# Opening normalisation and weight-split schedule across ScalarE, VectorE and GpSimd, plus lighter chaining in the routing step

A Trainium2 kernel in raw Bass, reviewed for correctness before it was run.

## The reference

~~~python
import jax, jax.numpy as jnp
from jax import lax
import numpy as np
D_MODEL = 1024
BATCH = 1
SEQ = 512
DEPTH = 2
DEC_BATCH = 8
DEC_SEQ = 1
PAST_LEN = 4096
PAGE_SIZE = 128
N_EVEN = (DEPTH + 1) // 2
N_ODD = DEPTH // 2
D_POOL = D_MODEL // 2
POOL_WINDOWS = (2, 4, 8, 16)
N_POOL_GROUPS = len(POOL_WINDOWS)
POOL_GROUP_DIM = D_POOL // N_POOL_GROUPS
POOL_HIST = max(POOL_WINDOWS) - 1
D_CONV = D_MODEL // 2
CONV_WIDTH = 3
CONV_HIST = CONV_WIDTH - 1
D_IN_EVEN = D_POOL + 3 * D_CONV
D_SGU = D_MODEL
CHUNK = 128
N_SGU_HEADS = 8
SGU_HEAD_DIM = D_SGU // N_SGU_HEADS
N_GROUPS = 4
EXPERTS_PER_GROUP = 4
N_EXPERTS = N_GROUPS * EXPERTS_PER_GROUP
TOP_K = 2
D_EXPERT = 512
EPS = 1e-6
kernel_name = "hybrid_pool_conv_sgu_hmoe_step"
def rmsnorm(x, g):
    xf = x.astype(jnp.float32)
    xf = xf * lax.rsqrt(jnp.mean(xf * xf, axis=-1, keepdims=True) + EPS)
    return (xf * g.astype(jnp.float32)).astype(x.dtype)
def pool_mixer(u, hist, w_pool, pool_scale):
    B, L, _ = u.shape
    ext = u if hist is None else jnp.concatenate([hist.astype(u.dtype), u], axis=1)
    n_prev = ext.shape[1] - L
    cs = jnp.cumsum(ext.astype(jnp.float32), axis=1)
    cs = jnp.pad(cs, ((0, 0), (1, 0), (0, 0)))
    hi = jnp.arange(n_prev + 1, n_prev + L + 1)
    cs_hi = cs[:, hi]
    outs = []
    for g, w in enumerate(POOL_WINDOWS):
        sl = slice(g * POOL_GROUP_DIM, (g + 1) * POOL_GROUP_DIM)
        lo = jnp.maximum(hi - w, 0)
        cnt = (hi - lo).astype(jnp.float32)[None, :, None]
        mean = (cs_hi[:, :, sl] - cs[:, lo, sl]) / cnt
        outs.append(mean - u[:, :, sl].astype(jnp.float32))
    d = jnp.concatenate(outs, axis=-1).astype(u.dtype).reshape(B, L, N_POOL_GROUPS, POOL_GROUP_DIM)
    y = jnp.einsum('blgc,gcd->blgd', d, w_pool).reshape(B, L, D_POOL)
    return y * pool_scale, ext[:, -POOL_HIST:]
def conv_mixer(b_gate, c_gate, x_b, hist, conv_w):
    z = c_gate * x_b
    L = z.shape[1]
    ext = jnp.concatenate([hist.astype(z.dtype), z], axis=1)
    y = conv_w[0] * ext[:, 0:L]
    for k in range(1, CONV_WIDTH):
        y = y + conv_w[k] * ext[:, k:k + L]
    return b_gate * y, ext[:, -CONV_HIST:]
def even_mixer(h, hist_pool, hist_conv, w_in, w_pool, pool_scale, conv_w, w_out):
    p = h @ w_in
    u_a = p[..., :D_POOL]
    b_g = p[..., D_POOL:D_POOL + D_CONV]
    c_g = p[..., D_POOL + D_CONV:D_POOL + 2 * D_CONV]
    x_b = p[..., D_POOL + 2 * D_CONV:]
    y_a, new_pool = pool_mixer(u_a, hist_pool, w_pool, pool_scale)
    y_b, new_conv = conv_mixer(b_g, c_g, x_b, hist_conv, conv_w)
    y = jnp.concatenate([y_a, y_b], axis=-1) @ w_out
    return y, new_pool, new_conv
def sgu_mixer(h, w_in, g_v, w_s, b_s, w_out):
    p = jax.nn.gelu(h @ w_in)
    u = p[..., :D_SGU]
    v = rmsnorm(p[..., D_SGU:], g_v)
    B, L, _ = v.shape
    c = min(L, CHUNK)
    n = L // c
    mask = jnp.tril(jnp.ones((c, c), dtype=w_s.dtype))
    w = w_s[:, :c, :c] * mask
    vh = v.reshape(B, n, c, N_SGU_HEADS, SGU_HEAD_DIM)
    mixed = jnp.einsum('hts,bnshd->bnthd', w, vh) + b_s[:, :c].T[None, None, :, :, None]
    y = (u * mixed.reshape(B, L, D_SGU)) @ w_out
    return y, v[:, -c:]
def hier_moe(h, w_rg, b_rg, w_re, b_re, w1, w3, w2):
    B, L, D = h.shape
    t = h.reshape(B * L, D)
    tf = t.astype(jnp.float32)
    pg = jax.nn.softmax(tf @ w_rg.astype(jnp.float32) + b_rg.astype(jnp.float32), axis=-1)
    pg_top, gi = lax.top_k(pg, 1)
    le = (tf @ w_re.astype(jnp.float32) + b_re.astype(jnp.float32)).reshape(-1, N_GROUPS, EXPERTS_PER_GROUP)
    le_sel = jnp.take_along_axis(le, gi[:, :, None], axis=1)[:, 0]
    pe = jax.nn.softmax(le_sel, axis=-1)
    pe_top, ei = lax.top_k(pe, TOP_K)
    pe_top = pe_top / jnp.sum(pe_top, axis=-1, keepdims=True)
    w_tok = pg_top * pe_top
    e_glob = gi * EXPERTS_PER_GROUP + ei
    gate = jnp.sum(jax.nn.one_hot(e_glob, N_EXPERTS, dtype=jnp.float32) * w_tok[..., None], axis=1)
    hid = jax.nn.silu(jnp.einsum('td,edf->tef', t, w1)) * jnp.einsum('td,edf->tef', t, w3)
    hid = hid * gate.astype(t.dtype)[:, :, None]
    y = jnp.einsum('tef,efd->td', hid, w2)
    return y.reshape(B, L, D)
def setup_inputs(seed: int = 0) -> dict:
    key = jax.random.key(seed)
    ks = jax.random.split(key, 24)
    f32 = jnp.float32
    def nrm(k, shape, scale):
        return jax.random.normal(k, shape, f32) * scale
    return {
        "x_prompt": nrm(ks[0], (BATCH, SEQ, D_MODEL), 1.0),
        "x_sample": nrm(ks[1], (DEC_BATCH, DEC_SEQ, D_MODEL), 1.0),
        "state_pool": nrm(ks[2], (N_EVEN, DEC_BATCH, POOL_HIST, D_POOL), 1.0),
        "state_conv": nrm(ks[3], (N_EVEN, DEC_BATCH, CONV_HIST, D_CONV), 1.0),
        "norm_mix": 1.0 + nrm(ks[4], (DEPTH, D_MODEL), 0.05),
        "w_in_even": nrm(ks[5], (N_EVEN, D_MODEL, D_IN_EVEN), D_MODEL ** -0.5),
        "w_pool": nrm(ks[6], (N_EVEN, N_POOL_GROUPS, POOL_GROUP_DIM, POOL_GROUP_DIM), POOL_GROUP_DIM ** -0.5),
        "pool_scale": 1.0 + nrm(ks[7], (N_EVEN, D_POOL), 0.1),
        "conv_w": nrm(ks[8], (N_EVEN, CONV_WIDTH, D_CONV), CONV_WIDTH ** -0.5),
        "w_out_even": nrm(ks[9], (N_EVEN, D_POOL + D_CONV, D_MODEL), (D_POOL + D_CONV) ** -0.5),
        "w_in_odd": nrm(ks[10], (N_ODD, D_MODEL, 2 * D_SGU), D_MODEL ** -0.5),
        "sgu_norm": 1.0 + nrm(ks[11], (N_ODD, D_SGU), 0.05),
        "w_sgu": nrm(ks[12], (N_ODD, N_SGU_HEADS, CHUNK, CHUNK), CHUNK ** -0.5),
        "b_sgu": 1.0 + nrm(ks[13], (N_ODD, N_SGU_HEADS, CHUNK), 0.1),
        "w_out_odd": nrm(ks[14], (N_ODD, D_SGU, D_MODEL), D_SGU ** -0.5),
        "norm_ffn": 1.0 + nrm(ks[15], (DEPTH, D_MODEL), 0.05),
        "w_router_group": nrm(ks[16], (DEPTH, D_MODEL, N_GROUPS), D_MODEL ** -0.5),
        "b_router_group": nrm(ks[17], (DEPTH, N_GROUPS), 0.01),
        "w_router_expert": nrm(ks[18], (DEPTH, D_MODEL, N_EXPERTS), D_MODEL ** -0.5),
        "b_router_expert": nrm(ks[19], (DEPTH, N_EXPERTS), 0.01),
        "w_gate": nrm(ks[20], (DEPTH, N_EXPERTS, D_MODEL, D_EXPERT), D_MODEL ** -0.5),
        "w_up": nrm(ks[21], (DEPTH, N_EXPERTS, D_MODEL, D_EXPERT), D_MODEL ** -0.5),
        "w_down": nrm(ks[22], (DEPTH, N_EXPERTS, D_EXPERT, D_MODEL), D_EXPERT ** -0.5),
        "norm_final": 1.0 + nrm(ks[23], (D_MODEL,), 0.05),
    }
def reference(x_prompt, x_sample, state_pool, state_conv, norm_mix, w_in_even, w_pool, pool_scale,
              conv_w, w_out_even, w_in_odd, sgu_norm, w_sgu, b_sgu, w_out_odd, norm_ffn,
              w_router_group, b_router_group, w_router_expert, b_router_expert,
              w_gate, w_up, w_down, norm_final):
    def run(x, pool_hists, conv_hists):
        new_pool, new_conv, new_v = [], [], []
        for i in range(DEPTH):
            j = i // 2
            h = rmsnorm(x, norm_mix[i])
            if i % 2 == 0:
                y, np_, nc_ = even_mixer(h, pool_hists[j], conv_hists[j], w_in_even[j], w_pool[j],
                                         pool_scale[j], conv_w[j], w_out_even[j])
                new_pool.append(np_)
                new_conv.append(nc_)
            else:
                y, nv_ = sgu_mixer(h, w_in_odd[j], sgu_norm[j], w_sgu[j], b_sgu[j], w_out_odd[j])
                new_v.append(nv_)
            x = x + y
            x = x + hier_moe(rmsnorm(x, norm_ffn[i]), w_router_group[i], b_router_group[i],
                             w_router_expert[i], b_router_expert[i], w_gate[i], w_up[i], w_down[i])
        return rmsnorm(x, norm_final), jnp.stack(new_pool), jnp.stack(new_conv), jnp.stack(new_v)
    zero_conv = jnp.zeros((BATCH, CONV_HIST, D_CONV), x_prompt.dtype)
    y_prompt, pool_p, conv_p, v_p = run(x_prompt, [None] * N_EVEN, [zero_conv] * N_EVEN)
    y_sample, pool_s, conv_s, v_s = run(x_sample, [state_pool[j] for j in range(N_EVEN)],
                                        [state_conv[j] for j in range(N_EVEN)])
    return (y_prompt, y_sample, pool_p, pool_s, conv_p, conv_s, v_p, v_s)
_drawn_inputs = setup_inputs
def setup_inputs(seed=0):
    import zlib
    import numpy as np
    out = dict(_drawn_inputs(seed))
    spreads = {}
    factors = {'b_router_group': 6.733, 'b_router_expert': 4.366}
    for name, (base, spread) in spreads.items():
        noise = np.random.default_rng([zlib.crc32(name.encode()), seed]).standard_normal(out[name].shape)
        drawn = base * np.exp(spread * noise) if base else spread * noise
        out[name] = __import__('jax').numpy.asarray(drawn.astype(out[name].dtype))
    for name, factor in factors.items():
        out[name] = (out[name] * factor).astype(out[name].dtype)
    return out
~~~

## The kernel before

This version passed the check below.

Parts that the change does not touch are left out, as marked.

~~~python
from contextlib import ExitStack
import concourse.bass as bass
from concourse import mybir
F32 = mybir.dt.float32
F32R = mybir.dt.float32r
BF16 = mybir.dt.bfloat16
I32 = mybir.dt.int32
U32 = mybir.dt.uint32
ALU = mybir.AluOpType
ACT = mybir.ActivationFunctionType
AX_X = mybir.AxisListType.X
P = 128
D = 1024
SEQ = 512
NS = 8
T = SEQ + NS
PARTS = [(0, 2 * P), (2 * P, T)]
NT = 5
ROWS = [P, P, P, P, NS]
KC = D // P
NG, EPG = 4, 4
NE = NG * EPG
DE = 512
FC = DE // P
PH, CH = 15, 2
WINDOWS = (2, 4, 8, 16)
NH = 8
EPS = 1e-6
MAX_OVER = 8
MAX_BLOCKS = NE + MAX_OVER
TABLE = MAX_BLOCKS + 2
BIG = -3.0e38
def need(eng, sem, count):
    if isinstance(count, int) and count <= 0:
        return
    eng.wait_ge(sem, count)
class Chain:
    def __init__(self, eng, sem):
        self.eng, self.sem, self.n = eng, sem, 0
    def __call__(self, ins):
        self.n += 1
        ins.then_inc(self.sem, 1)
        self.eng.wait_ge(self.sem, self.n)
def trunk(nc, x_prompt, x_sample, state_pool, state_conv, norm_mix, w_in_even, w_pool, pool_scale,
          conv_w, w_out_even, w_in_odd, sgu_norm, w_sgu, b_sgu, w_out_odd, norm_ffn, w_rg, b_rg,
          w_re, b_re, w_gate, w_up, w_down, norm_final, y_prompt, y_sample, pool_p, pool_s,
          conv_p, conv_s, v_p, v_s):
    with ExitStack() as ctx:
        def sb(name, shape, dt=F32):
            return ctx.enter_context(nc.sbuf_tensor(name, shape, dt))
        def sb_split(name, shape):
            offset = (nc.sbuf_base + 31) // 32 * 32
            full = sb(name, shape)
            return full, nc.alloc_sbuf_tensor_at(name + "_r", shape, F32R, offset=offset)
        def sem(name):
            return ctx.enter_context(nc.semaphore(name))
        def dram(name, shape):
            return nc.dram_tensor(name, shape, F32, kind="Internal").ap()
        xrows = dram("xrows", (T, D))
        yrows = dram("yrows", (MAX_BLOCKS * P, D))
        wpair = [[sb_split(f"wbuf_{k}{p}", [P, KC * T if (k, p) == ("gate", 1) else 4096])
                  for p in range(2)] for k in ("gate", "up", "down")]
        wbuf = [[full for full, _ in pair] for pair in wpair]
        wbuf_r = [[rounded for _, rounded in pair] for pair in wpair]
        x = sb("x", [P, NT, D])
        arena_a, arena_a_r = sb_split("arena_a", [P, 16 * T])
        arena_b, arena_b_r = sb_split("arena_b", [P, KC * T])
# ... lines 68 to 77 left out
        NV = 9
        vecT = sb("vecT", [P, KC, NV])
        wr = sb("wr", [P, 2, KC, NG + NE])
        br = sb("br", [P, 2, NG + NE])
        per_layer = sb("per_layer", [P, 4 * P + 4 * NS * (PH + CH)])
        wpool_sb = per_layer[:, 0:512].rearrange("p (g d) -> p g d", g=4)
# ... lines 84 to 90 left out
        rs = sb("rs", [P, 5, NT])
        lg = sb("lg", [P, NT, NG + NE])
        lg2 = sb("lg2", [P, NT * 5, 4])
        eq = sb("eq", [P, NT * 5, 4])
        oh = sb("oh", [P, 2, NT, 5, 4])
        goh = sb("goh", [P, NT, NG])
        best = sb("best", [P, 3, NT * 5])
        ex = sb("ex", [P, NT, 2 * NG])
        ex2 = sb("ex2", [P, NT, NG])
        r1 = sb("r1", [P, 5, NT])
        sel = sb("sel", [P, 2, NT, NE])
        prod = sb("prod", [P, 2, NT, NE])
        rows = sb("rows", [P, NT, NE])
# ... lines 104 to 122 left out
        thr2 = sb("thr2", [P, 4])
        valid = sb("valid", [P, NT])
        table_f = sb("table_f", [P, 2 * TABLE + 1])
        table = sb("table", [P, 2 * TABLE + 1], I32)
# ... lines 127 to 162 left out
        ps = ctx.enter_context(nc.psum_tensor("ps", [P, 8, 512], F32))
# ... lines 164 to 205 left out
        QUARTERS = [[2, 3, 0, 1], [2, 3, 0, 1]]
# ... lines 207 to 212 left out
        OUT_ORDER = [[0, 4, 1, 5, 2, 6, 3, 7], list(range(KC))]
        POOL_AFTER, POOL_BANK = [26, 28, 29, 31], [6, 4, 6, 4]
        PRODUCTS = ([(0, m, t) for t in range(2) for m in range(4)]
# ... lines 216 to 230 left out
        experts = [[expert_view(w, l) for w in (w_gate, w_up, w_down)] for l in range(2)]
        def load_pairs(eng):
            return NE // 2 + eng.value_load(table[0:1, 2 * TABLE:2 * TABLE + 1], min_val=0,
                                            max_val=MAX_OVER // 2)
        def run_blocks(eng, l, body):
            eng.wait_ge(table_ok, l + 1)
            pairs = load_pairs(eng)
            for b in range(3):
# ... lines 239 to 247 left out
        def small_loads(sp):
# ... lines 249 to 252 left out
            for l in range(2):
                sp.dma_start(wr[:, l, :, 0:NG], w_rg[l].rearrange("(c p) e -> p c e", p=P)).then_inc(ld_small, 16)
                sp.dma_start(wr[:, l, :, NG:], w_re[l].rearrange("(c p) e -> p c e", p=P)).then_inc(ld_small, 16)
            sp.dma_start(br[:, :, 0:NG], b_rg.partition_broadcast(P)).then_inc(ld_small, 16)
            sp.dma_start(br[:, :, NG:], b_re.partition_broadcast(P)).then_inc(ld_small, 16)
            sp.dma_start(w00[:, :], w_sgu[0, :, 0, 0:1].rearrange("h a -> (h a)").partition_broadcast(NS),
                          allow_slow_non_contiguous=True).then_inc(ld_small, 16)
        @block.sync
        def _(sp):
# ... lines 262 to 289 left out
            def experts_of(l):
# ... lines 291 to 308 left out
                with sp.Fori(1, pairs) as i:
                    for par in range(2):
                        b = 2 * i + par
                        e = sp.value_load(table[0:1, bass.ds(b, 1)], min_val=0, max_val=NE - 1)
                        for k, used in enumerate(("h1_mm", "h3_mm", "y_mm")):
                            sp.wait_ge(m[used], b - 1)
                            load_weights(l, k, par, experts[l][k][bass.ds(e, 1)].rearrange(
                                "a p c n -> (a p) c n"))
                return pairs
            projections(0, w_in_even, w_out_even)
            pairs = experts_of(0)
# ... lines 320 to 330 left out
        def _(pool):
# ... lines 332 to 336 left out
            pool.affine_select(out=before_b[:, :], in_=ones[:, :], compare_op=ALU.is_gt, fill=0.0,
                               base=0, pattern=[[1, P]], channel_multiplier=-1)
            pool.memset(ones_b[:, :], 1.0)
            pool.memset(zero16[:, :], 0.0)
            pool.affine_select(out=upto[:, :], in_=ones[:, :], compare_op=ALU.is_ge, fill=0.0,
                               base=0, pattern=[[1, P]], channel_multiplier=-1)
            flt = dict(allow_small_or_imprecise_dtypes=True)
            pool.memset(eps[:, :], EPS)
            pool.memset(ss[:, :, :], 1.0)
            pool.memset(lg[:, :, :], 0.0)
            pool.iota(pri[:, :], [[-1, 4]], base=4, channel_multiplier=0, **flt)
            pool.iota(eidx[:, :], [[1, NE]], base=0, channel_multiplier=0, **flt)
            pool.iota(jidx[:, :], [[1, MAX_OVER]], base=0, channel_multiplier=0, **flt)
            pool.iota(thr[:, :], [[P, 4]], base=P, channel_multiplier=0, **flt)
            pool.iota(count1[:, :], [[1, P]], base=1, channel_multiplier=0, **flt)
            pool.iota(tok_id[:, :, 0], [[0, NT]], base=0, channel_multiplier=1, **flt)
            pool.iota(tok_id[:, :, 1], [[P, NT]], base=0, channel_multiplier=0, **flt)
            pool.iota(thr2[:, :], [[2, 4]], base=0, channel_multiplier=0, **flt)
            pool.memset(valid[:, :], 1.0)
            step(pool.memset(table_f[:, :], 0.0))
            step(pool.affine_select(out=valid[:, NT - 1:NT], in_=ones[:, 0:1], compare_op=ALU.is_gt,
                                    fill=0.0, base=NS, pattern=[[0, 1]], channel_multiplier=-1))
            pool.sem_inc(consts, 1)
            pool.wait_ge(ld_in[0][0], 16)
            for m in range(4):
                pool.tensor_copy(chunk_hi[:, m, :, :], chunk_of(quarter_buf[0], m)).then_inc(w_hi_first, 1)
            pool.wait_ge(tr_done, NT)
            step(pool.memset(zeros, 0.0))
            for k in range(NE, MAX_BLOCKS):
                pool.dma_start(yrows[k * P:(k + 1) * P, :].rearrange("p (h d) -> p h d", h=2),
                               zeros.unsqueeze(1).to_broadcast([P, 2, 512])).then_inc(tails, 16)
            pool.dma_start(pool_s[0, :, 0:PH - 1, :], state_pool[0, :, 1:PH, :]).then_inc(state_st, 16)
            pool.dma_start(conv_s[0, :, 0:1, :], state_conv[0, :, 1:2, :]).then_inc(state_st, 16)
            for l in range(2):
                m = moe[l]
                if l == 1:
                    pool.dma_start(g_sgu, sgu_norm[0].partition_broadcast(P)).then_inc(ld_g[0], 16)
                    pool.wait_ge(vt_done, NT)
                    pool.dma_start(b_bc.rearrange("p h t -> p (h t)"),
                                   b_sgu[0].rearrange("h t -> (h t)").partition_broadcast(P)
                                   ).then_inc(ld_g[1], 16)
                def gather_rows(b, par):
                    pool.wait_ge(m["ids"], b + 1)
                    if not isinstance(b, int):
                        pool.sem_inc(m["turn"], 1)
                    pool.indirect_dma_start(
                        out=xg[par], out_offset=None, in_=xrows[:, :],
                        in_offset=bass.IndirectOffsetOnAxis(ap=ids[:, par:par + 1], axis=0)
                    ).then_inc(m["ld_x"][par], 16)
# ... lines 386 to 390 left out
                def body(b, par, i, last):
                    if not last:
                        pool.wait_ge(m["xT_mm"], b + 1)
                        gather_rows(b + 2, par)
                    if isinstance(b, int) and b == 0:
                        return
                    pool.wait_ge(m["y_d"], b)
                    pool.wait_ge(m["y_a"], b)
# ... lines 399 to 420 left out
                if l == 0:
                    for j in range(NT):
                        pool.wait_ge(tile_hi, NT + j + 1)
                        pool.tensor_tensor(hT_lo[:, :, tok(j)], hT[:, :, tok(j)], hT_hi[:, :, tok(j)].bitcast(F32),
                                           ALU.subtract).then_inc(tile_lo, 1)
        @block.tensor
        def _(pe):
            def transpose_tile(ph, j, src, first_bank):
                for c in range(KC):
                    last = pe.transpose(ps[:, first_bank + c // 4, (c % 4) * P:(c % 4) * P + ROWS[j]],
                                        src[0:ROWS[j], c * P:(c + 1) * P], ident[0:ROWS[j], 0:ROWS[j]])
                return last
            def normed_tile(ph, j):
                n = NT * ph + j
# ... lines 435 to 462 left out
            def project_in(l, extra):
                for j in range(NT - 1):
                    normed_tile(2 * l, j)
                if l == 0:
                    pe.wait_ge(vec_e, 2)
                product(l, 0)
                normed_tile(2 * l, NT - 1)
# ... lines 470 to 598 left out
            def extra0(n):
# ... lines 600 to 622 left out
                if n in POOL_AFTER:
                    g = POOL_AFTER.index(n)
                    if g == 0:
                        pe.wait_ge(ld_small, 16 * 8)
                        pe.wait_ge(vec_e, 4)
                    if g == 1:
                        pe.wait_ge(ost_e, 2)
# ... lines 630 to 679 left out
        def _(act):
# ... lines 681 to 685 left out
            def root(ph, j, src):
# ... lines 687 to 690 left out
                act.activation(rt[r, ph, j:j + 1], ss[r, ph, j:j + 1], ACT.Sqrt, bias=eps[r, :], scale=1.0 / D
                               ).then_inc(rt_done, 1)
            def evacuate(ph, j, dst):
                n = NT * ph + j
                row = (0, 2, 1, 3)[ph]
# ... lines 696 to 700 left out
                last.then_inc(ev_a, 1)
            def hi_tile(l, j):
                ph = 2 * l
                act.wait_ge(ev_d, NT * ph + j + 1)
                act.wait_ge(ev_a, NT * ph + j + 1)
                act.copy(hT_hi[:, :, tok(j)], hT[:, :, tok(j)]).then_inc(tile_hi, 1)
            def hi_chunk(l, c):
                q, m = c // 4, c % 4
                act.wait_ge(ld_in[l][q], 16)
                act.copy(chunk_hi[:, m, :, :], chunk_of(quarter_buf[q], m)).then_inc(w_hi, 1)
            def hi_piece(l, h, p):
                act.wait_ge(ld_out[l][h], 16)
# ... lines 713 to 723 left out
            def take_projection(l, func):
                for n, (q, m, part) in enumerate(PRODUCTS):
                    t0, t1 = PARTS[part]
                    act.wait_ge(mm_done, 32 * l + n + 1)
                    if l == 0 and n == 16:
                        act.wait_ge(vec_e, 4)
                    act.activation(pT[:, 4 * QUARTERS[l][q] + m, t0:t1], ps[:, n % 4, 0:t1 - t0],
                                   func).then_inc(mm_free, 1)
                    for c in range(4, 16):
                        if n == after_products(c):
                            hi_chunk(l, c)
                    if n >= 25 and n % 2:
                        hi_piece(l, 0, m)
                        hi_piece(l, 1, m)
                    if l == 0 and n == 22:
                        act.wait_ge(ost_t, 1)
                        act.copy(ost_z, ps[0:CH + NS, 4, :]).then_inc(ost_e, 1)
                    if l == 0 and n == 26:
                        act.wait_ge(ost_t, 2)
                        act.copy(ost_u, ps[0:PH + NS, 5, :]).then_inc(ost_e, 1)
                    if l == 0 and n in POOL_AFTER:
                        pooled(POOL_AFTER.index(n))
                    if l == 0 and n in (26, 28, 30):
                        convolved_hi((n - 26) // 2)
                    if l == 1 and n >= 20 and n % 2 == 0 and (n - 20) // 2 < NT:
                        v_square((n - 20) // 2)
                        if n == 28:
# ... lines 751 to 761 left out
            def experts_blocks(l):
# ... lines 763 to 777 left out
                    act.copy(down_hi, wbuf[2][par][:, :]).then_inc(m["dn_hi"], 1)
                act.wait_ge(xs_st, 16 * NT * (l + 1))
                rows_T(0)
                def body(b, par, i, last):
                    if not (isinstance(b, int) and b == 0):
                        hi_down(b - 1, 1 - par, (b + 1) // 2 if isinstance(b, int) else i)
                    act.wait_ge(m["h1_mm"], b + 1)
                    need(act, m["hid"], b)
                    act.activation(act_g, ps[:, 0, :], ACT.Silu).then_inc(m["silu"], 1)
                    if not last:
                        act.wait_ge(m["h3_mm"], b + 1)
                        rows_T(b + 1)
                    if not (isinstance(b, int) and b == 0):
                        result(b - 1, 1 - par, (b - 1) // 2 if isinstance(b, int) else i - 1)
                pairs = run_blocks(act, l, body)
                result(2 * pairs - 1, 1, pairs - 1)
            tables = Chain(act, table_in)
            def fetch_root_table():
                tables(act.activation(root_eps[:, :], eps[:, :], ACT.Sqrt))
            act.wait_ge(consts, 1)
            fetch_root_table()
            for j in range(NT):
                act.wait_ge(ld_x[j], 16)
                root(0, j, x[0:ROWS[j], j, :])
                if j == 1:
                    act.wait_ge(vec_e, 2)
                if j >= 1:
                    evacuate(0, j - 1, hT)
                    hi_tile(0, j - 1)
            evacuate(0, NT - 1, hT)
            hi_tile(0, NT - 1)
            for l in range(2):
                take_projection(l, ACT.Copy if l == 0 else ACT.Gelu_apprx_tanh)
                if l == 0:
                    convolved_hi(3)
                    act.wait_ge(ost_e, 2)
                    act.dma_start(conv_p[0, 0], ost_z[0:CH, :]).then_inc(out_st, 16)
                    act.dma_start(conv_s[0, :, CH - 1, :], ost_z[CH:CH + NS, :]).then_inc(out_st, 16)
                    act.dma_start(pool_p[0, 0], ost_u[0:PH, :]).then_inc(out_st, 16)
                    act.dma_start(pool_s[0, :, PH - 1, :], ost_u[PH:PH + NS, :]).then_inc(out_st, 16)
                else:
                    for j in range(NT):
                        act.wait_ge(mix_done, j + 1)
                        act.copy(hT_lo[:, :, tok(j)], pT[:, 0:8, tok(j)]).then_inc(p_hi, 1)
                    act.wait_ge(vn_done, NT)
                    act.dma_start(v_p[0, 0], xs[:, 3, :]).then_inc(out_st, 16)
                    act.dma_start(v_s[0].rearrange("b s d -> (b s) d"), xs[0:NS, 4, :]).then_inc(out_st, 16)
                ph = 2 * l + 1
                fetch_root_table()
                for j in range(NT):
                    act.wait_ge(x_upd, NT * l + j + 1)
                    root(ph, j, x[0:ROWS[j], j, :])
                    if j >= 1:
                        evacuate(ph, j - 1, rT)
                evacuate(ph, NT - 1, rT)
                exponentials(l)
                experts_blocks(l)
                if l == 0:
                    fetch_root_table()
                    for c in range(4):
                        hi_chunk(1, c)
                    for j in range(NT):
                        act.wait_ge(y_add, 2 * (j + 1))
                        root(2, j, x[0:ROWS[j], j, :])
                        if j >= 1:
                            evacuate(2, j - 1, hT)
                            hi_tile(1, j - 1)
                    evacuate(2, NT - 1, hT)
                    hi_tile(1, NT - 1)
            fetch_root_table()
            for j in range(NT):
# ... lines 849 to 855 left out
        def _(dve):
# ... lines 857 to 865 left out
            def gain(row, n):
                return vecT[:, 0:4, row:row + 1].to_broadcast([P, 4, n])
            def evacuate(ph, j, dst):
                n = NT * ph + j
                row = (0, 2, 1, 3)[ph]
                dve.wait_ge(tr_done, n + 1)
                src = ps[:, 4 + 2 * (j % 2), :].rearrange("p (c t) -> p c t", c=4)[:, :, 0:ROWS[j]]
                dve.tensor_tensor(dst[:, 0:4, tok(j)], src, gain(row, ROWS[j]), ALU.mult).then_inc(ev_d, 1)
            def bc(ap, shape):
                return ap.to_broadcast(shape)
            def first_best(src, top, onehot):
                s = [P, 5 * NT, 4]
                step(dve.tensor_reduce(top, src, AX_X, ALU.max))
                step(dve.tensor_tensor(eq[:, :, :], src, bc(top.unsqueeze(2), s), ALU.is_equal))
                step(dve.tensor_tensor(eq[:, :, :], eq[:, :, :], bc(pri[:, :].unsqueeze(1), s), ALU.mult))
                step(dve.tensor_reduce(best[:, 2, :], eq[:, :, :], AX_X, ALU.max))
                step(dve.tensor_tensor(onehot, eq[:, :, :], bc(best[:, 2, :].unsqueeze(2), s), ALU.is_equal))
            def one_hot(l, b, par, e=None):
                m = moe[l]
                need(dve, m["id_mm"], b - 1)
                s = [P, NT, P]
                if e is None:
                    e, first = b, 0.0
                else:
                    first = table_f[:, bass.ds(TABLE + b, 1)]
                dve.scalar_tensor_tensor(out=onehot[:, par, :, :], in0=bc(rank1[:, :, bass.ds(e, 1)], s),
                                         scalar=first, in1=bc(count1[:, :].unsqueeze(1), s),
                                         op0=ALU.subtract, op1=ALU.is_equal).then_inc(m["onehot"], 1)
            def token_numbers(l, b, par):
                m = moe[l]
                dve.wait_ge(m["id_mm"], b + 1)
                need(dve, m["xT_mm"], b - 1)
                dve.tensor_reduce(ids_f[:, par:par + 1], ps[:, 7, 4 * par:4 * par + 2], AX_X, ALU.add
                                  ).then_inc(m["ids_f"], 1)
                dve.wait_ge(m["ids_f"], b + 1)
                dve.tensor_copy(ids[:, par:par + 1], ids_f[:, par:par + 1]).then_inc(m["ids"], 1)
            def rows_T(l, b):
                m = moe[l]
                need(dve, m["xT_mm"], b + 1)
                src = ps[:, 5, :].rearrange("p (c s) -> p c s", c=4)
                dve.tensor_tensor(xgT[:, 0:4, :], src, gain(2 + l, P), ALU.mult).then_inc(m["xT_d"], 1)
            def route(l):
                s16 = [P, NT, NG, EPG]
                flat = [oh[:, k, :, :, :].rearrange("p t a j -> p (t a) j") for k in range(2)]
                first_best(lg[:, :, :].rearrange("p t (a j) -> p (t a) j", j=4), best[:, 0, :], flat[0])
                step(dve.tensor_tensor(goh[:, :, :], oh[:, 0, :, 0, :],
                                       bc(valid[:, :].unsqueeze(2), [P, NT, NG]), ALU.mult))
                step(dve.scalar_tensor_tensor(out=lg2[:, :, :], in0=flat[0], scalar=BIG,
                                              in1=lg[:, :, :].rearrange("p t (a j) -> p (t a) j", j=4),
                                              op0=ALU.mult, op1=ALU.add))
                first_best(lg2[:, :, :], best[:, 1, :], flat[1])
                for k in range(2):
                    step(dve.tensor_tensor(sel[:, k, :, :].rearrange("p t (g j) -> p t g j", g=NG),
                                           bc(goh[:, :, :].unsqueeze(3), s16), oh[:, k, :, 1:5, :], ALU.mult))
                dve.tensor_tensor(pairs_b[:, :, :], sel[:, 0, :, :], sel[:, 1, :, :], ALU.add).then_inc(rank_in, 1)
                tops = [best[:, k, :].rearrange("p (t a) -> p t a", t=NT) for k in range(2)]
                step(dve.tensor_tensor(ex[:, :, 0:NG], lg[:, :, 0:NG], bc(tops[0][:, :, 0:1], [P, NT, NG]),
                                       ALU.subtract))
                dve.tensor_tensor(ex[:, :, NG:], tops[1][:, :, 1:5], tops[0][:, :, 1:5], ALU.subtract
                                  ).then_inc(ex_in, 1)
                ov, ocs, oex, big, dlt = (c16[:, k, :] for k in range(5))
                dve.wait_ge(rank_mm, l + 1)
                cnt = ps[:, 5, 0:NE]
                rank = ps[:, 4, 0:NT * NE].rearrange("p (t e) -> p t e", t=NT)
                sE = [P, NT, NE]
                s2 = [P, 2, NT, NE]
                step(dve.scalar_tensor_tensor(out=rank1[:, :, :], in0=rank, scalar=1.0, in1=pairs_b[:, :, :],
                                              op0=ALU.add, op1=ALU.mult))
                th = over[:, 0:4, :].rearrange("p a e -> p (a e)").rearrange("p (e a) -> p e a", e=NE)
                step(dve.tensor_tensor(th, bc(cnt.unsqueeze(2), [P, NE, 4]),
                                       bc(thr[:, :].unsqueeze(1), [P, NE, 4]), ALU.is_gt))
                one_hot(l, 0, 0)
                one_hot(l, 1, 1)
                token_numbers(l, 0, 0)
                token_numbers(l, 1, 1)
                one_hot(l, 2, 0)
                step(dve.tensor_reduce(ov, th, AX_X, ALU.add))
                step(dve.tensor_tensor_scan(ocs, ov, zero16[:, :], 0.0, ALU.add, ALU.add))
                step(dve.tensor_tensor(oex, ocs, ov, ALU.subtract))
                sO = [P, MAX_OVER, NE]
                jb = bc(jidx[:, :].unsqueeze(2), sO)
                step(dve.tensor_tensor(over[:, :, :], bc(oex.unsqueeze(1), sO), jb, ALU.is_le))
                step(dve.tensor_tensor(over2[:, :, :], bc(ocs.unsqueeze(1), sO), jb, ALU.is_gt))
                step(dve.tensor_tensor(over[:, :, :], over[:, :, :], over2[:, :, :], ALU.mult))
                step(dve.tensor_tensor(over2[:, :, :], over[:, :, :], bc(eidx[:, :].unsqueeze(1), sO), ALU.mult))
                step(dve.tensor_reduce(table_f[:, NE:NE + MAX_OVER], over2[:, :, :], AX_X, ALU.add))
                step(dve.tensor_tensor(over2[:, :, :], over[:, :, :], bc(oex.unsqueeze(1), sO), ALU.mult))
                step(dve.tensor_reduce(o8[:, 0, :], over2[:, :, :], AX_X, ALU.add))
                step(dve.tensor_reduce(o8[:, 1, :], over[:, :, :], AX_X, ALU.add))
# ... lines 955 to 957 left out
                step(dve.tensor_scalar(table_f[:, TABLE + NE:TABLE + MAX_BLOCKS], o8[:, 3, :], float(P), None,
                                       ALU.mult))
                step(dve.tensor_tensor(o8[:, 0, 0:4], bc(ocs[:, NE - 1:NE], [P, 4]), thr2[:, :], ALU.is_gt))
                step(dve.tensor_reduce(table_f[:, 2 * TABLE:], o8[:, 0, 0:4], AX_X, ALU.add))
                step(dve.tensor_copy(table_f[:, 0:NE], eidx[:, :]))
# ... lines 963 to 968 left out
                step(dve.tensor_scalar(yr, rank1[:, :, :], float(P), None, ALU.is_le))
                step(dve.tensor_tensor(yr, yr, bc(dlt.unsqueeze(1), sE), ALU.mult))
                step(dve.scalar_tensor_tensor(out=yr, in0=rank1[:, :, :], scalar=-1.0, in1=yr, op0=ALU.add,
                                              op1=ALU.add))
                step(dve.tensor_tensor(yr, yr, bc(big.unsqueeze(1), sE), ALU.add))
                step(dve.tensor_tensor(prod[:, :, :, :], sel[:, :, :, :], bc(yr.unsqueeze(1), s2), ALU.mult))
                step(dve.tensor_reduce(slots_f[:, :, :], prod[:, :, :, :], AX_X, ALU.add))
                dve.tensor_copy(slots[:, :, :], slots_f[:, :, :]).then_inc(slots_ok, 1)
                dve.wait_ge(ex_out, l + 1)
                total, top, e2, both, share = (r1[:, k, :] for k in range(5))
                step(dve.tensor_reduce(total, ex[:, :, 0:NG], AX_X, ALU.add))
                step(dve.reciprocal(top, total))
                step(dve.tensor_tensor(ex2[:, :, :], ex[:, :, NG:], goh[:, :, :], ALU.mult))
                step(dve.tensor_reduce(e2, ex2[:, :, :], AX_X, ALU.add))
                step(dve.tensor_scalar(both, e2, 1.0, None, ALU.add))
# ... lines 984 to 986 left out
            def experts_blocks(l):
                m = moe[l]
                def hidden_T(b, split=True):
                    dve.wait_ge(m["hT_mm"], b + 1)
                    need(dve, m["y_mm"], b)
                    if not split:
                        dve.tensor_copy(hidT, ps[:, 4, :]).then_inc(m["hT_e"], 1)
                        return
                    dve.tensor_copy(hidT_hi, ps[:, 4, :]).then_inc(m["hT_hi"], 1)
                    dve.wait_ge(m["hT_hi"], b + 1)
# ... lines 997 to 1005 left out
                def body(b, par, i, last):
                    first = isinstance(b, int) and b == 0
                    if not first:
                        lo_down(b - 1, 1 - par)
# ... lines 1010 to 1039 left out
            def logits(l, j):
                r = slice(0, ROWS[j])
                dve.wait_ge(lg_mm, NT * l + j + 1)
                dve.scalar_tensor_tensor(out=lg[r, j, :], in0=ps[r, (4, 6)[j % 2], 0:NG + NE],
                                         scalar=rs[r, 2 * l + 1, j:j + 1], in1=br[r, l, :],
                                         op0=ALU.mult, op1=ALU.add).then_inc(lg_done, 1)
            def after_projection(l):
                ph = 2 * l + 1
                for j in range(NT):
                    add_projection(l, j)
                    if j >= 1:
                        evacuate(ph, j - 1, rT)
                    if j >= 2:
                        logits(l, j - 2)
                    if j == NT - 1:
                        evacuate(ph, j, rT)
                    scale_rows(ph, j)
                logits(l, NT - 2)
                logits(l, NT - 1)
                dve.wait_ge(lg_done, NT * (l + 1))
                route(l)
            def low(value_r, value, hi, done):
                dve.tensor_tensor(value_r, value, hi.bitcast(F32), ALU.subtract).then_inc(done, 1)
            def lo_tile(l, j):
                dve.wait_ge(tile_hi, NT * l + j + 1)
                low(hT_lo[:, :, tok(j)], hT[:, :, tok(j)], hT_hi[:, :, tok(j)], tile_lo)
            def lo_chunk(l, c):
                q, m = c // 4, c % 4
                if l == 0 and c < 4:
                    dve.wait_ge(w_hi_first, c + 1)
                else:
                    dve.wait_ge(w_hi, 16 * l + c + 1 - 4)
                low(chunk_of(quarter_lo[q], m), chunk_of(quarter_buf[q], m), chunk_hi[:, m, :, :], w_lo)
            def lo_pieces(l, p):
                for h in range(2):
                    dve.wait_ge(wo_hi, 8 * l + 2 * p + h + 1)
                    low(piece_of(half_lo[h], p), piece_of(half_buf[h], p), piece_of(half_hi[h], p), wo_lo)
            dve.wait_ge(consts, 1)
            dve.wait_ge(vec_t, 1)
            dve.tensor_copy(vecT[:, 0:4, :].rearrange("p c v -> p (c v)"), ps[:, 0, 0:4 * NV]).then_inc(vec_e, 1)
            dve.tensor_copy(vecT[:, 4:KC, 0:5],
                            ps[:, 0, 4 * NV:KC * NV].rearrange("p (c v) -> p c v", v=NV)[:, :, 0:5]
                            ).then_inc(vec_e, 1)
            for j in range(NT):
                dve.wait_ge(ld_x[j], 16)
                scale_rows(0, j)
                if j >= 1:
                    if j == 1:
                        dve.wait_ge(vec_e, 2)
                    evacuate(0, j - 1, hT)
                if j >= 2:
                    lo_tile(0, j - 2)
                if j >= 3:
                    lo_chunk(0, j - 3)
            lo_tile(0, NT - 2)
            evacuate(0, NT - 1, hT)
            lo_chunk(0, 2)
            lo_tile(0, NT - 1)
            lo_chunk(0, 3)
            dve.wait_ge(vec_t, 2)
            step(dve.tensor_copy(histT.rearrange("p g b t -> p (g b t)"), ps[:, 4, 0:4 * NS * PH]))
            dve.tensor_copy(chistT.rearrange("p g b t -> p (g b t)"),
                            ps[:, 5, 0:4 * NS * CH]).then_inc(vec_e, 1)
            dve.wait_ge(vec_t, 3)
            dve.tensor_tensor(wsT[:, :, :], ps[:, 6:8, :].rearrange("p b (h t) -> p (b h) t", h=4),
                              bc(upto[:, :].unsqueeze(1), [P, NH, P]), ALU.mult).then_inc(vec_e, 1)
            dve.wait_ge(ld_small, 16 * 8)
            step(dve.tensor_tensor(wdiag[:, :, :], bc(ident[0:NS, 0:NS].unsqueeze(1), [NS, NH, NS]),
                                   bc(w00[:, :].unsqueeze(2), [NS, NH, NS]), ALU.mult))
            lo_chunk(0, 4)
            step(dve.memset(rcnt[:, :, :], 1.0))
            for g, win in enumerate(WINDOWS):
                for t in range(win):
                    dve.memset(rcnt[:, g, t:t + 1], 1.0 / (t + 1))
                if win < 16:
                    dve.memset(rcnt[:, g, win:16], 1.0 / win)
            step(dve.memset(sumA[:, 0:16], 0.0))
            step(dve.memset(sumB[:, 0:16], 0.0))
            for c in range(5, 8):
                lo_chunk(0, c)
            for g in range(4):
                if g:
                    lo_chunk(0, 7 + g)
                dve.wait_ge(mm_free, 8 + 2 * g + 2)
                z, acc = pT[:, 12 + g, :], pT[:, 8 + g, :]
# ... lines 1125 to 1133 left out
            for g, win in enumerate(WINDOWS):
                lo_chunk(0, 11 + g)
                dve.wait_ge(mm_free, 16 + 2 * g + 2)
                u = pT[:, g, :]
# ... lines 1138 to 1151 left out
                dve.scalar_tensor_tensor(out=dif[:, g, SEQ:T], in0=hs2[:, g, :], scalar=1.0 / win,
                                         in1=u[:, SEQ:T], op0=ALU.mult, op1=ALU.subtract).then_inc(dif_done, 1)
            lo_chunk(0, 15)
            for g in range(4):
                dve.wait_ge(mm_free, 24 + 2 * g + 2)
# ... lines 1157 to 1167 left out
            for c in range(4):
                lo_chunk(1, c)
            for j in range(NT):
                combine(0, j)
                if j >= 1:
                    scale_rows(2, j - 1)
                if j >= 2:
                    evacuate(2, j - 2, hT)
            scale_rows(2, NT - 1)
            evacuate(2, NT - 2, hT)
            evacuate(2, NT - 1, hT)
            for c in range(4, 11):
                lo_chunk(1, c)
# ... lines 1181 to 1229 left out
_INS = ["x_prompt", "x_sample", "state_pool", "state_conv", "norm_mix", "w_in_even", "w_pool", "pool_scale",
# ... lines 1231 to 1233 left out
_OUTS = [(1, 512, 1024), (8, 1, 1024), (1, 1, 15, 512), (1, 8, 15, 512), (1, 1, 2, 512), (1, 8, 2, 512),
         (1, 1, 128, 1024), (1, 8, 1, 1024)]
def kernel(**inputs):
# ... lines 1237 to 1242 left out
    for name in _INS:
        a = _np.ascontiguousarray(inputs[name])
        arrays[f"in_{name}"] = a
        args.append(nc.dram_tensor(f"in_{name}", a.shape, _mybir.dt.from_np(a.dtype), kind="ExternalInput").ap())
    for i, shape in enumerate(_OUTS):
        args.append(nc.dram_tensor(f"out_{i}", shape, _mybir.dt.float32, kind="ExternalOutput").ap())
# ... lines 1249 to 1252 left out
~~~

## The change

The change shortens the start of the kernel and the routing chain. ScalarE and VectorE finish the row statistics and row scaling of all five token tiles before they evacuate any transposed tile. GpSimd makes the rounded copy of two first-quarter weight chunks instead of four, and ScalarE makes the other two. In `route`, a new `Chain.aside` issues an independent instruction without waiting at once, so the group mask and the first expert mask are covered by the wait of a later step.

~~~diff
--- before.py
+++ after.py
@@ -37,11 +37,13 @@
 class Chain:
     def __init__(self, eng, sem):
         self.eng, self.sem, self.n = eng, sem, 0
     def __call__(self, ins):
+        self.aside(ins)
+        self.eng.wait_ge(self.sem, self.n)
+    def aside(self, ins):
         self.n += 1
         ins.then_inc(self.sem, 1)
-        self.eng.wait_ge(self.sem, self.n)
 def trunk(nc, x_prompt, x_sample, state_pool, state_conv, norm_mix, w_in_even, w_pool, pool_scale,
           conv_w, w_out_even, w_in_odd, sgu_norm, w_sgu, b_sgu, w_out_odd, norm_ffn, w_rg, b_rg,
           w_re, b_re, w_gate, w_up, w_down, norm_final, y_prompt, y_sample, pool_p, pool_s,
           conv_p, conv_s, v_p, v_s):
@@ -357,9 +359,9 @@
             step(pool.affine_select(out=valid[:, NT - 1:NT], in_=ones[:, 0:1], compare_op=ALU.is_gt,
                                     fill=0.0, base=NS, pattern=[[0, 1]], channel_multiplier=-1))
             pool.sem_inc(consts, 1)
             pool.wait_ge(ld_in[0][0], 16)
-            for m in range(4):
+            for m in range(2):
                 pool.tensor_copy(chunk_hi[:, m, :, :], chunk_of(quarter_buf[0], m)).then_inc(w_hi_first, 1)
             pool.wait_ge(tr_done, NT)
             step(pool.memset(zeros, 0.0))
             for k in range(NE, MAX_BLOCKS):
@@ -798,15 +800,14 @@
             fetch_root_table()
             for j in range(NT):
                 act.wait_ge(ld_x[j], 16)
                 root(0, j, x[0:ROWS[j], j, :])
-                if j == 1:
-                    act.wait_ge(vec_e, 2)
-                if j >= 1:
-                    evacuate(0, j - 1, hT)
-                    hi_tile(0, j - 1)
-            evacuate(0, NT - 1, hT)
-            hi_tile(0, NT - 1)
+            act.wait_ge(vec_e, 2)
+            for j in range(NT):
+                evacuate(0, j, hT)
+                hi_tile(0, j)
+            hi_chunk(0, 2)
+            hi_chunk(0, 3)
             for l in range(2):
                 take_projection(l, ACT.Copy if l == 0 else ACT.Gelu_apprx_tanh)
                 if l == 0:
                     convolved_hi(3)
@@ -907,17 +908,19 @@
             def route(l):
                 s16 = [P, NT, NG, EPG]
                 flat = [oh[:, k, :, :, :].rearrange("p t a j -> p (t a) j") for k in range(2)]
                 first_best(lg[:, :, :].rearrange("p t (a j) -> p (t a) j", j=4), best[:, 0, :], flat[0])
-                step(dve.tensor_tensor(goh[:, :, :], oh[:, 0, :, 0, :],
-                                       bc(valid[:, :].unsqueeze(2), [P, NT, NG]), ALU.mult))
+                step.aside(dve.tensor_tensor(goh[:, :, :], oh[:, 0, :, 0, :],
+                                             bc(valid[:, :].unsqueeze(2), [P, NT, NG]), ALU.mult))
                 step(dve.scalar_tensor_tensor(out=lg2[:, :, :], in0=flat[0], scalar=BIG,
                                               in1=lg[:, :, :].rearrange("p t (a j) -> p (t a) j", j=4),
                                               op0=ALU.mult, op1=ALU.add))
+                def chosen(k):
+                    return dve.tensor_tensor(sel[:, k, :, :].rearrange("p t (g j) -> p t g j", g=NG),
+                                             bc(goh[:, :, :].unsqueeze(3), s16), oh[:, k, :, 1:5, :], ALU.mult)
+                step.aside(chosen(0))
                 first_best(lg2[:, :, :], best[:, 1, :], flat[1])
-                for k in range(2):
-                    step(dve.tensor_tensor(sel[:, k, :, :].rearrange("p t (g j) -> p t g j", g=NG),
-                                           bc(goh[:, :, :].unsqueeze(3), s16), oh[:, k, :, 1:5, :], ALU.mult))
+                step(chosen(1))
                 dve.tensor_tensor(pairs_b[:, :, :], sel[:, 0, :, :], sel[:, 1, :, :], ALU.add).then_inc(rank_in, 1)
                 tops = [best[:, k, :].rearrange("p (t a) -> p t a", t=NT) for k in range(2)]
                 step(dve.tensor_tensor(ex[:, :, 0:NG], lg[:, :, 0:NG], bc(tops[0][:, :, 0:1], [P, NT, NG]),
                                        ALU.subtract))
@@ -1064,12 +1067,12 @@
                 dve.wait_ge(tile_hi, NT * l + j + 1)
                 low(hT_lo[:, :, tok(j)], hT[:, :, tok(j)], hT_hi[:, :, tok(j)], tile_lo)
             def lo_chunk(l, c):
                 q, m = c // 4, c % 4
-                if l == 0 and c < 4:
+                if l == 0 and c < 2:
                     dve.wait_ge(w_hi_first, c + 1)
                 else:
-                    dve.wait_ge(w_hi, 16 * l + c + 1 - 4)
+                    dve.wait_ge(w_hi, 16 * l + c + 1 - 2)
                 low(chunk_of(quarter_lo[q], m), chunk_of(quarter_buf[q], m), chunk_hi[:, m, :, :], w_lo)
             def lo_pieces(l, p):
                 for h in range(2):
                     dve.wait_ge(wo_hi, 8 * l + 2 * p + h + 1)
@@ -1082,20 +1085,17 @@
                             ).then_inc(vec_e, 1)
             for j in range(NT):
                 dve.wait_ge(ld_x[j], 16)
                 scale_rows(0, j)
+            dve.wait_ge(vec_e, 2)
+            for j in range(NT):
+                evacuate(0, j, hT)
                 if j >= 1:
-                    if j == 1:
-                        dve.wait_ge(vec_e, 2)
-                    evacuate(0, j - 1, hT)
-                if j >= 2:
-                    lo_tile(0, j - 2)
-                if j >= 3:
-                    lo_chunk(0, j - 3)
-            lo_tile(0, NT - 2)
-            evacuate(0, NT - 1, hT)
+                    lo_tile(0, j - 1)
+                if j in (2, 3):
+                    lo_chunk(0, j - 2)
+            lo_tile(0, NT - 1)
             lo_chunk(0, 2)
-            lo_tile(0, NT - 1)
             lo_chunk(0, 3)
             dve.wait_ge(vec_t, 2)
             step(dve.tensor_copy(histT.rearrange("p g b t -> p (g b t)"), ps[:, 4, 0:4 * NS * PH]))
             dve.tensor_copy(chistT.rearrange("p g b t -> p (g b t)"),
~~~

## The check

The check is the build for the chip, then a run in the instruction-level simulator with its race detector on. The run must end, and the outputs must be finite and agree with the reference within bounds. The ways it can end:

A. it passes
B. a data race: two accesses to the same memory (SBUF, PSUM or DRAM) that nothing orders, a PSUM bank conflict among them
C. a semaphore race: a wait that different increments can meet, or an increment or clear that is not ordered with a wait and can change what the wait sees
D. deadlock or hang: instructions wait on each other for ever, whether the build finds the cycle, the simulator stops, or the run times out
E. NaN or inf turns up in an output or on the way
F. wrong values: finite, but they differ from the reference by more than the check allows
G. a read of memory that was never written or still holds another tile's data, or an access out of bounds
H. the build refuses the kernel: no space, an operand or instruction that the hardware rules do not allow, or a check of the builder such as low-precision accumulation
I. the chip stops the program with an error

## The review, before the run

**`Chain.aside`.** `__call__` now runs `self.aside(ins)` and then waits for `self.n`. An aside raises `n`, so the next step waits for a total that includes it. All increments come from one in-order engine, so no other increment can meet the wait.

**`route`.** The Trainium skill's VectorE page says a same-engine read-after-write needs a semaphore, so each reader was checked.
- `goh` is issued aside. Its input `oh[:, 0]` was closed by the last step of `first_best`.
- The `lg2` step does not read `goh`, and its wait covers `goh`.
- `chosen(0)` reads `goh` after that wait and writes only `sel[:, 0]`. The second `first_best` touches `lg2`, `best`, `eq`, `pri` and `oh[:, 1]`, so the two are disjoint.
- `step(chosen(1))` waits for everything before `pairs_b` reads both halves of `sel`.
- In layer 1 the earlier write of `sel[:, 0]` follows layer 0's visible VectorE reads, which were closed by steps.

**`w_hi` and `w_hi_first` counts.** GpSimd gives `w_hi_first` 2 increments, and `lo_chunk(0, 0)` and `lo_chunk(0, 1)` wait for 1 and 2.
- ScalarE gives `w_hi` one increment each for chunks 2 to 15 of layer 0, which is 14. Chunk 2 waits for 1, chunk 3 for 2, chunk 4 for 3 and chunk 15 for 14.
- Layer 1 chunk `c` waits for `16 + c + 1 - 2 = 15 + c`, which is 14 plus its own `c + 1`. That holds from `c = 0` to 15.
- A wait on either semaphore in the code left out would be stale. The natural wait for the consumers is `w_lo`, which implies the rounded copy.

**`chunk_hi`.** Slots 2 and 3 are now first written by ScalarE after `ld_in[0][0]`. VectorE reads them behind `w_hi`. The later overwrite by `hi_chunk(0, 4 + m)` follows `mm_done`, which stands behind the product's use of the low part.

**Start-up, engine by engine.** ScalarE's roots need only `ld_x` and `consts`. VectorE raises `vec_e` to 2 before its loop, so both new `wait_ge(vec_e, 2)` lines are met.
- `x` has `NT` slots, and `xs` is indexed by tile up to 4, so scaling all five tiles first reuses nothing.
- Tile transposes alternate bank pairs 4/5 and 6/7. Tile 2 needs the evacuation of tile 0, and neither engine needs tile 2 before that evacuation.

**The doubtful place: TensorE order against VectorE order.** TensorE runs `product(l, 0)` between tile 3 and tile 4, so `evacuate(0, 4)` on VectorE waits behind that product.
- The old order had finished `lo_tile` 0 to 3 and `lo_chunk` 0 and 1 by then. The new order has finished `lo_tile` 0 to 2 and `lo_chunk` 0 and 1.
- Product 0 is `(0, 0, 0)`: chunk 0 over tokens 0 to 255, which are tiles 0 and 1. It needs `tile_lo` of 2 and `w_lo` of 1, and both are met.
- Only a wait for four low tiles in the omitted body of `product` would close a cycle. `PARTS` splits exactly at tile 2, so that is unlikely. This deserves the least trust.

**After tile 4.** ScalarE's `hi_tile(0, 4)` waits for `ev_d` of 5, which VectorE gives before it waits for chunk 2. ScalarE then makes chunks 2 and 3 before `take_projection`, and those need only the weight load. Product 2 can then run, and nothing points back.

**GpSimd.** It reaches `wait_ge(tr_done, NT)` after two copies. That count still implies all roots, scalings and transposes of phase 0, so `zeros` is as safe as before.

**Numerics.** The high part still lands in the same rounded buffer by a copy, and the low part is still the difference from it. ScalarE already did this for later chunks. Shapes, banks and allocations do not change.

Chances: A 0.88, B 0.03, C 0.01, D 0.05, E 0.005, F 0.01, G 0.005, H 0.005, I 0.005.

Forecast: A

## The result

The version passed the check.

## Which parts matter

Each of these was run through the same check:

- the change without its part at lines 802 to 808 (from `if j == 1:`) of the kernel before: deadlocked ("DeadlockException: Deadlock detected! / simulate(): machine quiescent with 8 timeline(s) still parked — deadlock: /   core 0 I-340: parked on SemWait { wait: SyncWait { sync_type: semaphore, id: 148, ant_name: Some("tr_done"), wait_mode: sem_ge_imm, wait_value: Some(5), wait_reg: None }, receive_overhead_ns: 35 }")
- the change without its part at lines 1068 to 1097 (from `if l == 0 and c < 4:`) of the kernel before: deadlocked ("DeadlockException: Deadlock detected! / simulate(): machine quiescent with 59 timeline(s) still parked — deadlock: /   core 0 I-353: parked on SemWait { wait: SyncWait { sync_type: semaphore, id: 187, ant_name: Some("xs_st"), wait_mode: sem_ge_imm, wait_value: Some(80), wait_reg: None }, receive_overhead_ns: 8 }")

## Why

The start-up holds because VectorE's new order comes with ScalarE's new order, which it needs. ScalarE now issues `root(0, j, ...)` for all tiles, and then loops over `evacuate(0, j, hT)` and `hi_tile(0, j)`. VectorE issues all `scale_rows(0, j)` and then its own evacuations. The body of `scale_rows` is left out, but the root it uses is signalled by `rt_done`, so it very likely waits for that tile's root.

The run without the ScalarE part deadlocked, and the printed code gives a cycle for it.
- In the old ScalarE order, trip `j == 1` does `root(0, 1)`, `evacuate(0, 0)` and `hi_tile(0, 0)`, and only then comes `root(0, 2)`.
- `hi_tile(0, 0)` contains `act.wait_ge(ev_d, NT * ph + j + 1)`, that is `ev_d` of 1.
- In the new VectorE order, `evacuate(0, 0)`, which gives that increment, stands after `scale_rows(0, 4)`, and so after `scale_rows(0, 2)`.
- ScalarE therefore waits for VectorE's first evacuation, while VectorE waits at `scale_rows(0, 2)` for a root that ScalarE issues later.

Tile 4 is then never transposed, which fits the parked wait for `tr_done` of 5. GpSimd's `pool.wait_ge(tr_done, NT)` is such a wait. The same run also lacked `hi_chunk(0, 2)` and `hi_chunk(0, 3)`. On VectorE, `lo_chunk(0, 2)` stands after `evacuate(0, 4)`, which itself needs `tr_done` of 5, so the missing copies do not explain that stall. Whether they alone would also hang was not run.

The weight chunks hold because three places agree on the number two: GpSimd's `for m in range(2)`, ScalarE's two added copies, and VectorE's `if l == 0 and c < 2` with the offset `- 2`. ScalarE gives 14 increments of `w_hi` in layer 0, and layer 1 chunk `c` waits for `15 + c`.

The run without the VectorE part deadlocked as the counts predict. The old `lo_chunk(0, 2)` waits for `w_hi_first` of 3, and GpSimd gives only 2. In the old VectorE order that wait stands after `evacuate(0, NT - 1, hT)`, so `tr_done` can reach 5 and GpSimd can go on.

The parked wait is `xs_st` of 80, which is `16 * NT` for layer 0. After the GpSimd wait for `tr_done`, the printed code has a memset, its wait, eight `yrows` stores and two state copies. If instruction numbers follow code order, 340 plus those twelve leads to 353, the number reported. This fits GpSimd as the waiter, although its `xs_st` line is left out. VectorE's stuck wait for a third `w_hi_first` is then the root.

An offset left at `- 4` with ScalarE making two more copies would fail in another way. With `c < 2` kept, chunk 2 would be given `w_hi` of -1, chunk 3 of 0, and chunk 4 of 1, which chunk 2's copy already gives, so none of these counts would cover the copy that VectorE needs there (not run).

`route` holds because every result issued aside is covered by a later step's wait before it is read. `goh` is covered by the `lg2` step. `sel[:, 0]` is covered by the first step of the second `first_best`, and also by `step(chosen(1))` before `pairs_b`. Issuing `chosen(1)` aside would let `pairs_b` read `sel[:, 1]` with no wait (not run).

The evidence does not settle each part alone. No run left out the `route` part or the GpSimd part. The waits inside `product`, `normed_tile` and `scale_rows` are left out, so the order on TensorE rests on the pass itself.

## On a chip

No run on a chip is shown, and nothing shown measures whether the new order saves time. The Trainium skill's VectorE page says that a same-engine read-after-write with no wait can read stale data on silicon; by the printed code each aside result is waited for before it is read, so the asides in `route` show no such exposure.

## The review in hindsight

The forecast was right. The deciding steps were the count of 14 `w_hi` increments against the offset `- 2`, and the statement that "ScalarE's roots need only `ld_x` and `consts`", which, as far as the printed code shows, leaves VectorE's run of scalings nothing to wait for in a circle.

One flaw is real. The review checked the new ScalarE order and the new VectorE order mostly one by one. Its doubt about TensorE's `product` was fair, since that body is left out, but the coupling that a run showed to be fatal when half applied was never named: `hi_tile` waits for `ev_d`, so VectorE may scale all tiles before its first evacuation only if ScalarE issues all roots before its first `hi_tile`. The printed bodies of `hi_tile` and of the two loops show this, apart from the omitted wait in `scale_rows`.

## What to carry to other kernels

When loops on two engines that wait for each other are reordered, write both orders side by side and follow one full round of waits, because one new order against one old order can close a cycle, as a run here showed. When work moves from one producer's semaphore to another's, recount every increment and every threshold, including offsets carried into later layers. When a wait is dropped after an instruction, name the later wait that covers it and check that it stands before the first reader of its result and before any write to its inputs or output.
